# A change to a kernel

A Trainium2 kernel in raw Bass. Each change is traced through the code before it is run; then its result is given, and at the end why.

## The inputs

From the reference program:

~~~python
D_MODEL = 1024
BATCH = 1
SEQ = 512
DEPTH = 2
D_CONV = D_MODEL
CONV_WIDTH = 3
RET_HEADS = 4
RET_QK_DIM = 128
RET_V_DIM = 256
RET_QK = RET_HEADS * RET_QK_DIM
RET_V = RET_HEADS * RET_V_DIM
CHUNK = 128
ROPE_BASE = 10000.0
D_FF = 4 * D_MODEL
EPS = 1e-6
MAX_START = 1024
IN_SIZES = (D_CONV, D_CONV, D_CONV, RET_QK, RET_QK, RET_V, RET_V, D_MODEL, D_MODEL)
D_IN = 3 * D_CONV + 2 * RET_QK + 2 * RET_V + 2 * D_MODEL
DEPTH_2 = 1
GRID_W = 64
CTX_LEN = 256
N_MIXERS = 2
N_MOD = 6
NORM_EPS = 1e-6
NA_HEADS = 16
NA_HEAD_DIM = D_MODEL // NA_HEADS
NA_WIN_H = 8
NA_WIN_W = 16
HY_FILTER_WIDTH = 64
HY_EMB_DIM = 33
HY_BANDS = (HY_EMB_DIM - 1) // 2
HY_SHORT_WIDTH = 3
HY_DECAY_TARGET = 1e-2
HY_SHORT_DECAY_PCT = 0.3
HY_LONG_DECAY_PCT = 1.5
D_FF_2 = 2816
FFN_CONV_WIDTH = 3
_drawn_inputs = setup_inputs
def setup_inputs(seed=0):
    out = dict(first_inputs(seed))
    for name, value in second_inputs(seed + 1).items():
        if name != "x":
            out[name + "_2"] = value
    return out
def setup_inputs(seed=0):
    import zlib
    import numpy as np
    out = dict(_drawn_inputs(seed))
    spreads = {}
    factors = {'ret_norm': 6.576,
     'norm_final': 2.727,
     'l0_norm1_2': 7.842,
     'l0_na_q_gain_2': 8.0,
     'l0_na_k_gain_2': 8.0,
     'l0_na_rpb_2': 8.0,
     'l0_ffn_conv_b_2': 31.567,
     'l0_norm2_2': 8.0}
    for name, (base, spread) in spreads.items():
        noise = np.random.default_rng([zlib.crc32(name.encode()), seed]).standard_normal(out[name].shape)
        drawn = base * np.exp(spread * noise) if base else spread * noise
        out[name] = __import__('jax').numpy.asarray(drawn.astype(out[name].dtype))
    for name, factor in factors.items():
        out[name] = (out[name] * factor).astype(out[name].dtype)
    return out
~~~

## The kernel

This version passes the check below. Parts that the changes do not touch are left out, as marked.

~~~python
from contextlib import ExitStack
import numpy as np
import concourse.bass as bass
from concourse import mybir
F32 = mybir.dt.float32
F32R = mybir.dt.float32r
I32 = mybir.dt.int32
ACT = mybir.ActivationFunctionType
ALU = mybir.AluOpType
AX_X = mybir.AxisListType.X
P = 128
D = 1024
DT = D // P
S = 512
DEPTH = 2
EPS = 1e-6
RING = 4
BLK = DT * P
LOW_COLS = 2 * P
RH, RQK, RV = 4, 128, 256
TOK = S // P
ROPE_BASE = 10000.0
FF = 4 * D
FF_GROUPS = FF // D
V_WIDE = 512
# ... lines 26 to 31 left out
O_JOBS = DT
JOB_V = 0
JOB_QK = JOB_V + V_JOBS
JOB_G = JOB_QK + QK_JOBS
# ... lines 36 to 38 left out
EARLY_G = 2
JOB_O = JOB_MIX + PAIR_JOBS
JOB_FF = JOB_O + O_JOBS
FF_GROUP_JOBS = 2 * DT
LAYER_JOBS = JOB_FF + FF_GROUPS * FF_GROUP_JOBS
# ... lines 44 to 50 left out
TILE_FF = TILE_H2 + DT
LAYER_TILES = TILE_FF + FF_GROUPS * DT
# ... lines 53 to 61 left out
MOD_ORDER = [t for g in range(FF_GROUPS) for t in
             [g * MOD_CTX + s for s in range(MOD_CTX)] + [2 * DT + g * MOD_REST + s for s in range(MOD_REST)]]
MOD_ORDER += range(2 * DT + FF_GROUPS * MOD_REST, MOD_TILES)
CTX = 256
GRID_W, GRID_H = 64, S // 64
NH, HD = 16, 64
WIN = 16
# ... lines 69 to 79 left out
HEAD_KEYS = S + CTX
# ... lines 81 to 86 left out
VA, VB, VC, VD, VE, VX0, VX1 = range(7)
# ... lines 88 to 93 stand in the diff
FF2_T = FF2 // P
FF2_GROUPS = [8, 8, 6]
ATT_JOB = DEPTH * LAYER_JOBS
ATT_ROUND = ATT_JOB // RING
ATT_JOBS = 3 * TILES
WO_JOB = ATT_JOB + ATT_JOBS
# ... lines 100 to 106 left out
PAR_NORM2 = PAR_NORM1 + DT
PAR_RET = PAR_NORM2 + DT
PAR_CONV = PAR_RET + DT
PAR_LAYER = PAR_CONV + 3 * DT
# ... lines 111 to 114 left out
PAR_KG = PAR_QG + 1
# ... lines 116 to 121 left out
PARAMS = -(-(PAR_COND + 2 * DT) // 8) * 8
# ... lines 123 to 129 left out
def build(nc, x, ctx_in, weights, mod_weights, params, positions, decay, key_mask, rpb, block_ones, ident, out):
    ROUNDS = weights.shape[0] // RING
    X_PARTS, X_PART = DT // 2, 2
    LATE = 2
    ctx = ExitStack()
    with ctx:
        sem = lambda name: ctx.enter_context(nc.semaphore(name))
        KB = 1024
        base = -(-nc.sbuf_base // 64) * 64
        def at(name, offset, shape, dt=F32):
            return nc.alloc_sbuf_tensor_at(name, [P, *shape], dt, offset=base + offset)
# ... lines 141 to 143 left out
        X = at("X", 0, [DT, S])
        H_hi, H_lo, Hf, Hlf = pair("H", 16 * KB)
        A_hi, A_lo, Af, Alf = pair("A", 48 * KB)
        B_hi, B_lo, Bf, Blf = pair("B", 80 * KB)
        C_hi, C_lo, Cf, Clf = pair("C", 112 * KB)
        w_raw = at("w_raw", 144 * KB, [RING, BLK])
        w_hi = at("w_hi", 160 * KB, [RING, BLK], F32R)
        w_lo = at("w_lo", 176 * KB, [RING, BLK], F32R)
        decay_sb = at("decay_sb", 192 * KB, [RH, S])
        rope = at("rope", 200 * KB, [2, S])
        par = at("par", 204 * KB, [PARAMS])
# ... lines 155 to 160 left out
        rstd = at("rstd", 207 * KB, [S])
# ... lines 162 to 164 left out
        root_of = lambda h: Alf[:, RH + h, :]
        wo_hi = at("wo_hi", 212 * KB, [BLK], F32R)
# ... lines 167 to 172 stand in the diff
        E = at("E", 104 * KB, [4, S])
        ROOT, SUMSQ = 2, 3
        SQUARES = (2, 0)
# ... lines 176 to 190 left out
        quarter = at("quarter", 211 * KB + 256, [3])
# ... lines 192 to 219 left out
        MIN, SUM, INV, IDLE = 0, 2, 4, 6
        CTX_BANK, SUM_BANK, SCORE_BANKS, TURN_BANK, OUT_BANK = 2, 3, (4, 5), 6, 7
        ps = ctx.enter_context(nc.psum_tensor("ps", [P, 8, 512], F32))
        NORM_BANK, MOD_BANK, TOKEN_BANK = 4, 5, 6
        mod_turns = ps[:, MOD_BANK:MOD_BANK + 3, :].rearrange("p b (s n) -> p (b s) n", n=P)
        RET_BANKS, VAR_BANK = (4, 5, 1), 0
        O_BANKS = (2, 6)
        WO_BANK, SHIFT_BANK = 5, 6
        EARLY_BANKS = (0, 6)
        WARM_UP = 14
        w_loaded = [sem(f"w_loaded{q}") for q in range(RING)]
        w_hi_ready = sem("w_hi_ready")
        w_lo_ready = sem("w_lo_ready")
        jobs_done = sem("jobs_done")
        bank_free = sem("bank_free")
        tiles_ready = sem("tiles_ready")
# ... lines 236 to 287 left out
        mod_reduced = sem("mod_reduced")
# ... lines 289 to 313 left out
        turned = sem("turned")
# ... lines 315 to 320 stand in the diff
        def vector(which, m=0, who=0):
# ... lines 322 to 334 left out
        def by_tile(ap, first, count, offset=0):
# ... lines 336 to 350 left out
        def ctx_values(T):
# ... lines 352 to 357 stand in the diff
            return bass.AP(tensor=own.tensor, offset=own.offset,
                           ap=[list(own.ap[0]), [BIAS_SLOTS * BIAS_LEN - o, 2], [1, KEYS]])
        block = ctx.enter_context(nc.Block())
        @block.sync
        def _(sp):
            for j in range(X_PARTS):
                part, cols = slice(j * X_PART, (j + 1) * X_PART), slice(0, BLK)
                if j == 0:
                    sp.dma_start(X[:, 0, :], x[:, 0, :]).then_inc(first_tile_loaded, 16)
                    sp.dma_start(w_raw[:, 0, 0:V_WIDE], weights[0][:, 0:V_WIDE]).then_inc(first_weights_loaded, 16)
                    part, cols = slice(1, X_PART), slice(V_WIDE, BLK)
                sp.dma_start(X[:, part, :], x[:, part, :]).then_inc(x_loaded[j], 16)
                sp.dma_start(w_raw[:, j, cols], weights[j][:, cols]).then_inc(w_loaded[j], 16)
                if j == 1:
                    sp.dma_start(z_pos[:, :], positions).then_inc(positions_loaded, 16)
            def load_rounds(first, last):
                with sp.Fori(first, last) as i:
# ... lines 375 to 385 stand in the diff
                    sp.dma_start(toeplitz[:, head % 2, :], rpb[head + 2]).then_inc(toep_loaded[head % 2], 16)
            for n in range(ATT_JOB, ATT_JOB + 2 * RING - 1):
                load(n)
# ... lines 389 to 408 left out
        def _(pool):
            def low(n, q, hi=None, lo=None, first=False):
                if hi is None:
                    hi, lo = w_hi[:, q, :], w_lo[:, q, :]
                pool.wait_ge(w_hi_ready, n + 1)
                for c in range(V_WIDE if first else 0, BLK, LOW_COLS):
                    last = nc.gpsimd.tensor_tensor(lo[:, c:c + LOW_COLS], w_raw[:, q, c:c + LOW_COLS],
                                                   hi[:, c:c + LOW_COLS].bitcast(F32), ALU.subtract)
                last.then_inc(w_lo_ready, 1)
            def low_rounds(first, last):
# ... lines 419 to 424 stand in the diff
                core = L * LAYER_JOBS + JOB_G + EARLY_G + RING - 1
                low_rounds(L * LAYER_JOBS // RING + (L == 0), core // RING)
                for n in range(core // RING * RING, core):
                    low(n, n % RING)
                for h in range(RH):
                    pool.wait_ge(o_copied, L * RH + (h + 1))
                    nc.gpsimd.tensor_tensor(Alf[:, h, :], Alf[:, h, :], Alf[:, RH + h, :],
# ... lines 432 to 438 stand in the diff
                pool.wait_ge(toep_loaded[head % 2], (head // 2 + 1) * 16)
# ... lines 440 to 442 left out
                for kind in range(3):
# ... lines 444 to 446 left out
                    last = nc.gpsimd.tensor_tensor(
# ... lines 448 to 464 left out
                low(WO_JOB + RING + q, q)
# ... lines 466 to 474 stand in the diff
                pe.wait_ge(bank_free, n + 1)
                for k in range(kt):
                    if tiles is not None:
                        pe.wait_ge(tiles_ready, tiles + (k + 1))
                    mm = product(ps[:, q if bank is None else bank, :], (w_hi[:, q, k * P:(k + 1) * P], w_lo[:, q, k * P:(k + 1) * P]),
                                 (hi[:, k, :], lo[:, k, :]), k == 0, k == kt - 1)
                mm.then_inc(jobs_done, 1)
            def jobs(n0, count, hi, lo, tiles, kt=DT):
# ... lines 483 to 488 stand in the diff
                    if v:
                        pe.wait_ge(mod_reduced, v // 2 * FF_GROUPS)
                    for t in range(TOK):
                        nc.tensor.matmul(ps[:, TOKEN_BANK, 2 * t:2 * t + 2], E[:, SUMSQ, t * P:(t + 1) * P],
# ... lines 493 to 499 left out
            def first_products():
# ... lines 501 to 505 left out
                pe.wait_ge(tiles_ready, 1)
                for t in range(TOK):
                    nc.tensor.matmul(ps[:, t, :], H_lo[:, 0, t * P:(t + 1) * P], w_hi[:, 0, 0:V_WIDE],
                                     start=False, stop=False)
                pe.wait_ge(first_low, 1)
# ... lines 511 to 516 stand in the diff
                    if i == 1:
                        pe.wait_ge(rt_ready, 2 * L + 1)
                        if L:
                            pe.wait_ge(mod_read, L)
                    for q in range(RING):
                        if i == 0 and q == (2 if L else 3):
                            norm_sum(2 * L, True)
                        halves = L == 0 and i == 0 and q < 2
# ... lines 525 to 595 left out
            for L in range(DEPTH):
# ... lines 597 to 608 left out
                with pe.Fori(0, PAIR_JOBS // RING) as i:
                    for q in range(RING):
                        if q % 2 == 0:
                            job(n + JOB_MIX + i * RING + q, q, H_hi, H_lo, tiles + TILE_H)
                        else:
# ... lines 614 to 622 stand in the diff
                            job(ng + m, m % RING, H_hi, H_lo, tiles + TILE_H2)
                    elif L == DEPTH - 1 and g == FF_GROUPS - 1:
                        for m in range(DT):
                            job(ng + m, m % RING, H_hi, H_lo, tiles + TILE_H2)
                            if m == 4:
                                pe.wait_ge(ctx_ss_ready, 1)
                                nc.tensor.matmul(ps[:, NORM_BANK, 0:CTX], ones[:, :], ctx_sum[:, :], start=True,
# ... lines 630 to 636 stand in the diff
                    pe.wait_ge(mod_reduced, L * FF_GROUPS + g)
# ... lines 638 to 640 left out
                    for s, src in enumerate(summed):
                        mm = nc.tensor.transpose(ps[:, MOD_BANK + s // TOK, s % TOK * P:(s % TOK + 1) * P], src,
                                                 ident_sb[:, :])
                    mm.then_inc(mod_used, 1)
# ... lines 645 to 931 left out
        def _(act):
# ... lines 933 to 935 left out
            def ahead(r, q):
                s = (q + RING - 1) % RING
                m = r if q == 0 else r + 1
                if isinstance(m, int) and m >= ROUNDS:
                    return
                act.wait_ge(w_loaded[s], (m + 1) * 16)
                act.wait_ge(jobs_done, m * RING + (s + 1))
                nc.scalar.activation(w_hi[:, s, :], w_raw[:, s, :], ACT.Copy).then_inc(w_hi_ready, 1)
            def ahead_at(n):
                ahead(n // RING if n % RING == RING - 1 else n // RING - 1, (n + 1) % RING)
            def phase(r0, rounds, epilogue=None, per_body=1):
                with act.Fori(0, rounds // per_body) as i:
                    for s in range(per_body * RING):
                        r, q = r0 + i * per_body + s // RING, s % RING
                        ahead(r, q)
                        if epilogue is not None:
                            epilogue(r, i, s)
# ... lines 953 to 973 left out
            def final_parts(n, m):
                act.wait_ge(bank_free, n + m + RING + 1)
                nc.scalar.activation(E[:, SQUARES[m % 2] if m else SUMSQ, :], X[:, m, :], ACT.Square,
                                     scale=weigh_roots[:, m:m + 1]).then_inc(sq_done, 1)
                nc.scalar.activation(early[:, SQUARES1[m % 2] if m else SUM1, :], X[:, m, :], ACT.Square).then_inc(sq1_done, 1)
                nc.scalar.activation(in_columns(Hlf[:, m, :]), by_column(X[:, m, :]), ACT.Copy,
                                     scale=both_gains[:, m:m + 1]).then_inc(u_ready, 1)
            def stream_parts(n, m, base, L):
                act.wait_ge(bank_free, n + m + RING + 1)
                stream_high(m, base, L)
                nc.scalar.activation(E[:, SQUARES[m % 2] if m else SUMSQ, :], X[:, m, :], ACT.Square).then_inc(sq_done, 1)
            def norm_round(r, v, by_token=False):
                ahead(r, 0)
# ... lines 987 to 992 stand in the diff
            def ctx_high(m):
# ... lines 994 to 1032 left out
            for L in range(DEPTH):
# ... lines 1034 to 1069 left out
                for h in range(RH):
# ... lines 1071 to 1076 left out
                    nc.scalar.activation(root_of(h), ps[:, VAR_BANK, :], ACT.Sqrt, bias=eps[:, :],
                                         scale=1.0 / RV).then_inc(dev_ready, 1)
# ... lines 1079 to 1084 left out
                for m in range(O_JOBS):
                    ahead(r + (JOB_O + m) // RING, m % RING)
                    stream_parts(L * LAYER_JOBS + JOB_O, m, PAR_NORM2, L)
                for g in range(FF_GROUPS):
# ... lines 1089 to 1097 stand in the diff
                        act.wait_ge(jobs_done, ATT_JOB - FF_GROUP_JOBS + RING)
                        act.dma_start(ctx_sb[:, :, :], ctx_in).then_inc(ctx_loaded, 16)
                        for m in range(DT):
                            ahead(rg + m // RING, m % RING)
                            if m == 0:
                                act.wait_ge(ctx_loaded, 16)
                                nc.scalar.activation(ctx_sq[:, :, :], ctx_sb[:, :, :], ACT.Square).then_inc(ctx_squared, 1)
                            if m == 4:
                                act.wait_ge(ctx_ms_ready, 1)
                                nc.scalar.activation(ctx_root[:, :], ps[:, NORM_BANK, 0:CTX], ACT.Sqrt, bias=eps[:, :],
                                                     scale=1.0 / D).then_inc(ctx_rt_ready, 1)
                            if m >= 6:
                                ctx_high(m - 6)
# ... lines 1111 to 1120 stand in the diff
                                if m < 6:
                                    ctx_high(2 + m)
                                final_parts(rg * RING + DT, m)
            act.wait_ge(jobs_done, ATT_JOB + RING)
            act.wait_ge(mod_used, DEPTH * FF_GROUPS + 1)
# ... lines 1126 to 1276 left out
        def _(dve):
# ... lines 1278 to 1284 left out
            def column(base, L, m=0):
                return par[:, bass.ds(L * PAR_LAYER + m + base, 1)]
# ... lines 1287 to 1404 left out
            for L in range(DEPTH):
# ... lines 1406 to 1552 left out
                finish_stream(2 * L + 1, DT - 1, gain).then_inc(ss_ready, 1)
# ... lines 1554 to 1559 left out
                def ctx_low(m):
                    dve.wait_ge(hc_high, m + 1)
# ... lines 1562 to 1570 stand in the diff
                                V.tensor_reduce(ctx_sum[:, :], ctx_sq[:, :, :].rearrange("p k t -> p t k"), AX_X,
                                                ALU.add).then_inc(ctx_ss_ready, 1)
                            if context and s == 5:
                                dve.wait_ge(ctx_rt_ready, 1)
                                V.reciprocal(ctx_root[:, :], ctx_root[:, :])
                                fence()
                            if context and s >= 6:
                                ctx_block(s - 6)
                            job_done(rg + i + s // RING, q)
                            V.tensor_tensor(E[:, q % 2, :], ps[:, q, :], rstd[:, :], ALU.mult).then_inc(bank_free, 1)
                            fence()
# ... lines 1582 to 1587 stand in the diff
                    sums = [(0, MOD_GROUP, mod_w[:, :, 0:P])]
                    if L == 0:
# ... lines 1590 to 1599 left out
                def ff_down(rg, g):
                    last_group = g == FF_GROUPS - 1
                    gain = lambda m: column(PAR_NORM1 + m, L + 1)
                    for m in range(DT):
                        step = mod_step(g, m)
# ... lines 1605 to 1610 stand in the diff
                            if m < 6:
# ... lines 1612 to 1618 left out
                    if last_group and L == DEPTH - 1:
                        finish_last(DT - 1)
                    elif last_group:
# ... lines 1622 to 1629 stand in the diff
                    reduced = V.tensor_reduce(by_tile(mod, first, MOD_GROUP), mod_turns[:, 0:MOD_GROUP, :], AX_X, ALU.add)
# ... lines 1631 to 1633 left out
                    reduced.then_inc(mod_reduced, 1)
# ... lines 1635 to 1637 left out
                if L == 0:
                    own = by_tile(mod_ctx, 0, 2 * DT)
                    V.tensor_tensor(own, own, by_tile(par, 0, 2 * DT, PAR_BCTX), ALU.add).then_inc(mod_read, 1)
# ... lines 1641 to 1820 left out
            for g, kt in enumerate(FF2_GROUPS):
# ... lines 1822 to 1851 left out
                for i in range(DT // RING):
                    for q in range(RING):
# ... lines 1854 to 1856 left out
                        for half in range(2 if very_last else 1):
                            cols = slice(half * S // 2, (half + 1) * S // 2) if very_last else slice(0, S)
                            add = V.scalar_tensor_tensor(out=X[:, m, cols], in0=ps[:, q, cols], scalar=vector(G2, m),
# ... lines 1860 to 1872 left out
    at = 3 * DT
# ... lines 1874 to 1878 left out
    both = lambda *parts: np.stack(parts, 1).reshape(-1, P, D)
# ... lines 1880 to 1910 left out
        first = np.clip(qc - WIN // 2, 0, GRID_W - WIN)[:, None]
# ... lines 1912 to 1924 left out
    half = RQK // 2
# ... lines 1926 to 1964 left out
~~~

## The check

Each version is built for the chip and then run in the instruction-level simulator with its race detector on. The run must end, and the outputs must be finite and agree with the reference within bounds. A version can fail by a data race, a semaphore race, a deadlock, NaN or inf, wrong values, a read of memory that it has not written, or a refusal by the build. The simulator fills memory that was never written with NaN and refuses most reads of bytes that still belong to an earlier tile.

## Change 1, to the kernel above

~~~diff
--- before.py
+++ after.py
@@ -88,6 +88,16 @@
 CHUNK_COLS = [[KEYS, KEYS + P, 64, 0], [KEYS, KEYS + P, 0, 128], [KEYS, KEYS + P, 128, 0], [KEYS, KEYS + P, 64, 128]]
 SHARED_V = [VB, VD]
 OWN_V = [[(VA, slice(0, 64)), (VC, slice(0, P))], [(VC, slice(0, P)), (VE, slice(64, P))]]
+FAST = ((0, 1), (0, 2), (0, 3), (1, 1), (1, 2))
+FAST_JOBS = {L * LAYER_JOBS + JOB_FF + g * FF_GROUP_JOBS + 2 * j: (L, g, j)
+             for L, g in FAST for j in range(DT // 2)}
+PAIR_OF = {n: i for i, n in enumerate(sorted(FAST_JOBS))}
+HALF_T = S // 2
+HALF_K = DT // 2
+T1, T2, T3, T4 = range(4)
+PIECES = ("A11", "S3", "S2", "S4", "A12", "S1", "A22")
+PLACE = {"A11": 0, "S3": 1, "S2": 2, "S4": 3, "A12": 4, "S1": 6, "A22": 7}
+READY_ORDER = (1, 0, 3, 2, 5, 4, 7, 6)
 MASKED = 1e30
 BIG = 3e38
 FF2 = 2816
@@ -167,6 +177,13 @@
         wo_lo = at("wo_lo", 216 * KB, [BLK], F32R)
         w5_hi = at("w5_hi", 48 * KB, [BLK], F32R)
         w5_lo = at("w5_lo", 52 * KB, [BLK], F32R)
+        set_hi = at("set_hi", 160 * KB, [2 * RING, V_WIDE], F32R)
+        set_lo = at("set_lo", 176 * KB, [2 * RING, V_WIDE], F32R)
+        set_lo_f = at("set_lo_f", 176 * KB, [2 * RING, V_WIDE])
+        T_hi = at("T_hi", 112 * KB, [4, HALF_K, HALF_T], F32R)
+        T_lo = at("T_lo", 128 * KB, [4, HALF_K, HALF_T], F32R)
+        T_lo_f = at("T_lo_f", 128 * KB, [4, HALF_K, HALF_T])
+        kept = at("kept", 108 * KB, [2, HALF_T])
         shift_parts = at("shift_parts", 220 * KB, [DT, 2], F32R)
         up_shift = at("up_shift", 220 * KB + 64, [2])
         turns = at("turns", 128 * KB, [2, S])
@@ -315,6 +332,20 @@
         pt_ready = sem("pt_ready")
         weighed = sem("weighed")
         o_split = sem("o_split")
+        piece_summed = {piece: sem(f"{piece}_summed") for piece in ("S1", "S2", "S3", "S4")}
+        piece_high = {piece: sem(f"{piece}_high") for piece in PIECES if piece != "A22"}
+        piece_low = {piece: sem(f"{piece}_low") for piece in PIECES if piece != "A22"}
+        piece_used = {piece: sem(f"{piece}_used") for piece in PIECES if piece != "S4"}
+        first_copied = sem("first_copied")
+        second_kept = sem("second_kept")
+        third_kept = sem("third_kept")
+        quarters_added = sem("quarters_added")
+        diff_ready = sem("diff_ready")
+        diff_scaled = sem("diff_scaled")
+        t_whole = sem("t_whole")
+        t_high = sem("t_high")
+        t_ready = sem("t_ready")
+        e_squared = sem("e_squared")
         conv_ready = sem("conv_ready")
         out_stored = sem("out_stored")
         by_group = mod[:, :].rearrange("p (g s w) -> p g s w", s=MOD_GROUP, w=2)
@@ -352,6 +383,21 @@
             return ps[:, CTX_BANK, CTX:2 * CTX] if T else ps[:, OUT_BANK, 0:CTX]
         def ctx_sums(T):
             return ps[:, CTX_BANK, CTX:2 * CTX] if T else ps[:, SUM_BANK, 0:CTX]
+        def place(piece, pair):
+            return PLACE[piece] + (2 * (pair % 2) if piece == "S4" else 0)
+        def raw_of(piece, n):
+            block, half = {"A11": (0, 0), "A12": (0, 1), "A22": (1, 1)}[piece]
+            return w_raw[:, (n + block) % RING, half * V_WIDE:(half + 1) * V_WIDE]
+        def halves(ap):
+            return ap.rearrange("p (a n) -> p a n", n=HALF_T)
+        def free_of(engine, piece, n):
+            j, i = FAST_JOBS[n][2], PAIR_OF[n]
+            if j == 0:
+                engine.wait_ge(jobs_done, n + place(piece, i) // 2 + 1)
+            elif piece == "S4":
+                engine.wait_ge(jobs_done, n + 2)
+            else:
+                engine.wait_ge(piece_used[piece], i)
         def head_bias(head, kind):
             o = (head % BIAS_SLOTS) * BIAS_LEN + kind * KEYS
             own = bias[:, o:o + KEYS]
@@ -375,11 +421,25 @@
                     for q in range(RING):
                         sp.wait_ge(w_lo_ready, i * RING + (q - RING + 1))
                         sp.dma_start(w_raw[:, q, :], weights[i * RING + q]).then_inc(w_loaded[q], 16)
+            def load(n):
+                before = n - RING
+                if before - before % 2 in PAIR_OF:
+                    if before % 2 == 0:
+                        sp.wait_ge(w_lo_ready, before + 2)
+                        sp.wait_ge(piece_summed["S1"], PAIR_OF[before] + 1)
+                else:
+                    sp.wait_ge(w_lo_ready, before + 1)
+                sp.dma_start(w_raw[:, n % RING, :], weights[n]).then_inc(w_loaded[n % RING], 16)
             sp.wait_ge(first_low, 2)
-            load_rounds(1, ATT_ROUND)
-            def load(n):
-                sp.wait_ge(w_lo_ready, n - RING + 1)
-                sp.dma_start(w_raw[:, n % RING, :], weights[n]).then_inc(w_loaded[n % RING], 16)
+            done = 1
+            for L, g in FAST:
+                start = (L * LAYER_JOBS + JOB_FF + g * FF_GROUP_JOBS) // RING + 1
+                if start > done:
+                    load_rounds(done, start)
+                for n in range(start * RING, start * RING + DT):
+                    load(n)
+                done = start + DT // RING
+            load_rounds(done, ATT_ROUND)
             def load_reach(head):
                 if head + 2 < NH:
                     sp.wait_ge(bias_ready, head + 1)
@@ -419,6 +479,23 @@
                 with pool.Fori(first, last) as i:
                     for q in range(RING):
                         low(i * RING + q, q)
+            def piece_lows(piece, n):
+                i = PAIR_OF[n]
+                s = place(piece, i)
+                whole = raw_of(piece, n) if piece[0] == "A" else set_lo_f[:, s, :]
+                if piece == "S2":
+                    pool.wait_ge(piece_summed["S4"], i + 1)
+                if piece == "A22":
+                    pool.wait_ge(w_hi_ready, n + 2)
+                else:
+                    pool.wait_ge(piece_high[piece], i + 1)
+                for c in range(0, V_WIDE, LOW_COLS):
+                    last = nc.gpsimd.tensor_tensor(set_lo[:, s, c:c + LOW_COLS], whole[:, c:c + LOW_COLS],
+                                                   set_hi[:, s, c:c + LOW_COLS].bitcast(F32), ALU.subtract)
+                if piece == "A22":
+                    last.then_inc(w_lo_ready, 2)
+                else:
+                    last.then_inc(piece_low[piece], 1)
             for n in range(RING):
                 low(n, n, first=n < 2)
             for L in range(DEPTH):
@@ -432,7 +509,25 @@
                                             ALU.add).then_inc(squares_added, 1)
                 for n in range(core, core // RING * RING + RING):
                     low(n, n % RING)
-                low_rounds(core // RING + 1, (L + 1) * LAYER_JOBS // RING)
+                done = core // RING + 1
+                for g in range(FF_GROUPS):
+                    n = L * LAYER_JOBS + JOB_FF + g * FF_GROUP_JOBS
+                    if (L, g) not in FAST:
+                        continue
+                    low_rounds(done, n // RING)
+                    for piece in ("A11", "S2", "A12", "S4", "A22"):
+                        piece_lows(piece, n)
+                    for j in range(DT // 2):
+                        m = n + 2 * j
+                        if j + 1 < DT // 2:
+                            piece_lows("A11", m + 2)
+                        if j:
+                            piece_lows("A22", m)
+                        if j + 1 < DT // 2:
+                            for piece in ("S2", "S4", "A12"):
+                                piece_lows(piece, m + 2)
+                    done = (n + DT) // RING
+                low_rounds(done, (L + 1) * LAYER_JOBS // RING)
             def head_biases(head):
                 if head < 2:
                     pool.wait_ge(bias_cleared, 1)
@@ -466,9 +561,10 @@
             low_rounds(WO_ROUND + 2, ROUNDS)
         @block.tensor
         def _(pe):
-            def product(dst, w, xs, start, stop):
+            def product(dst, w, xs, start, stop, joined=False):
                 for a, (l, r) in enumerate(((0, 0), (0, 1), (1, 0))):
-                    mm = nc.tensor.matmul(dst, w[l], xs[r], start=start and a == 0, stop=stop and a == 2)
+                    mm = nc.tensor.matmul(dst, w[l], xs[r], start=start and a == 0, stop=stop and a == 2,
+                                          skip_group_check=joined)
                 return mm
             def job(n, q, hi, lo, tiles, kt=DT, bank=None):
                 pe.wait_ge(w_lo_ready, n + 1)
@@ -483,6 +579,49 @@
                 with pe.Fori(0, count // RING) as i:
                     for q in range(RING):
                         job(n0 + i * RING + q, q, hi, lo, tiles, kt)
+            def quarter(piece, n, dst, B, start=False):
+                i = PAIR_OF[n]
+                s = place(piece, i)
+                if piece == "A22":
+                    pe.wait_ge(w_lo_ready, n + 2)
+                else:
+                    pe.wait_ge(piece_low[piece], i + 1)
+                for k in range(HALF_K):
+                    cols = slice(k * P, (k + 1) * P)
+                    mm = product(dst, (set_hi[:, s, cols], set_lo[:, s, cols]), B(k), start and k == 0, k == HALF_K - 1, True)
+                if piece == "S4":
+                    mm.then_inc(jobs_done, 2)
+                else:
+                    mm.then_inc(piece_used[piece], 1)
+            def fast_pair(n, part):
+                i, q = PAIR_OF[n], n % RING
+                left, right = slice(0, HALF_T), slice(HALF_T, S)
+                B11 = lambda k: (H_hi[:, k, left], H_lo[:, k, left])
+                B21 = lambda k: (H_hi[:, HALF_K + k, left], H_lo[:, HALF_K + k, left])
+                B22 = lambda k: (H_hi[:, HALF_K + k, right], H_lo[:, HALF_K + k, right])
+                T = lambda t: lambda k: (T_hi[:, t, k, :], T_lo[:, t, k, :])
+                c11, c21 = ps[:, q, left], ps[:, q, right]
+                c12 = ps[:, q + 1, left]
+                if part == 1:
+                    pe.wait_ge(bank_free, n + 2)
+                    quarter("A11", n, c11, B11, start=True)
+                elif part == 7:
+                    quarter("S3", n, c21, T(T3))
+                elif part == 6:
+                    pe.wait_ge(first_copied, i + 1)
+                    quarter("S2", n, c12, T(T2))
+                elif part == 2:
+                    pe.wait_ge(first_copied, i + 1)
+                    quarter("A12", n, c11, B21)
+                elif part == 5:
+                    pe.wait_ge(second_kept, i + 1)
+                    quarter("S1", n, c12, T(T1))
+                elif part == 4:
+                    pe.wait_ge(quarters_added, i + 1)
+                    quarter("A22", n, c21, T(T4))
+                else:
+                    pe.wait_ge(quarters_added, i + 1)
+                    quarter("S4", n, c12, B22)
             def norm_sum(v, by_token=False):
                 pe.wait_ge(ss_ready, v + 1)
                 if by_token:
@@ -511,6 +650,18 @@
                 for t in range(TOK):
                     nc.tensor.matmul(ps[:, t, :], H_hi[:, 0, t * P:(t + 1) * P], w_lo[:, 0, 0:V_WIDE],
                                      start=False, stop=False)
+            def down_part(n, first, last, hi, lo, ready):
+                q = n % RING
+                if first == 0:
+                    pe.wait_ge(w_lo_ready, n + 1)
+                    pe.wait_ge(bank_free, n + 2 - n % 2)
+                for at in range(first, last):
+                    k = READY_ORDER[at]
+                    pe.wait_ge(tiles_ready, ready + at + 1)
+                    mm = product(ps[:, q, :], (w_hi[:, q, k * P:(k + 1) * P], w_lo[:, q, k * P:(k + 1) * P]),
+                                 (hi[:, k, :], lo[:, k, :]), at == 0, at == DT - 1)
+                if last == DT:
+                    mm.then_inc(jobs_done, 1)
             def value_jobs(L, n0, tiles):
                 pe.wait_ge(bank_free, n0 + RING)
                 for i in range(V_JOBS // RING):
@@ -614,9 +765,34 @@
                             job(n + JOB_MIX + i * RING + q, q, B_hi, B_lo, tiles + TILE_BZ)
                 jobs(n + JOB_O, O_JOBS, A_hi, A_lo, tiles + TILE_MIX)
                 for g in range(FF_GROUPS):
-                    hi, lo = ((A_hi, A_lo), (C_hi, C_lo))[g % 2]
+                    hi, lo = (C_hi, C_lo) if (L, g) == (DEPTH - 1, FF_GROUPS - 1) else (A_hi, A_lo)
                     ng = n + JOB_FF + g * FF_GROUP_JOBS
-                    if g == 0:
+                    ready = tiles + TILE_FF + g * DT
+                    if (L, g) in FAST:
+                        if g == 1:
+                            pe.wait_ge(t_ready, 4 * (L + 1))
+                        pairs = [ng + 2 * j for j in range(DT // 2)]
+                        for j, m in enumerate(pairs):
+                            fast_pair(m, 1)
+                            fast_pair(m, 7)
+                            if j:
+                                fast_pair(m - 2, 4)
+                            fast_pair(m, 6)
+                            if j:
+                                fast_pair(m - 2, 3)
+                            fast_pair(m, 5 if j == DT // 2 - 1 else 2)
+                            fast_pair(m, 2 if j == DT // 2 - 1 else 5)
+                        fast_pair(pairs[-1], 4)
+                        fast_pair(pairs[-1], 3)
+                        down_part(ng + DT, 0, 6, hi, lo, ready)
+                        down_part(ng + DT + 1, 0, 6, hi, lo, ready)
+                        down_part(ng + DT, 6, DT, hi, lo, ready)
+                        down_part(ng + DT + 1, 6, DT, hi, lo, ready)
+                        for m in range(2, DT):
+                            if m == 2:
+                                pe.wait_ge(bank_free, ng + DT + m + 2)
+                            job(ng + DT + m, m % RING, hi, lo, None)
+                    elif g == 0:
                         job(ng, 0, H_hi, H_lo, tiles + TILE_H2)
                         norm_sum(2 * L + 1)
                         for m in range(1, DT):
@@ -630,7 +806,8 @@
                                                  stop=True).then_inc(ctx_ms_ready, 1)
                     else:
                         jobs(ng, DT, H_hi, H_lo, tiles + TILE_H2)
-                    jobs(ng + DT, DT, hi, lo, tiles + TILE_FF + g * DT)
+                    if (L, g) not in FAST:
+                        jobs(ng + DT, DT, hi, lo, ready)
                     pe.wait_ge(mod_summed, L * FF_GROUPS + g + 1)
                     if L == 0 and g == 0:
                         pe.wait_ge(ident_loaded, 16)
@@ -987,6 +1164,106 @@
                 root(v, rstd[:, :], by_token)
                 for q in range(1, RING):
                     ahead(r, q)
+            def piece_highs(piece, n):
+                i = PAIR_OF[n]
+                s = place(piece, i)
+                if piece[0] == "A":
+                    block = n + (piece[1] == "2")
+                    act.wait_ge(w_loaded[block % RING], (block // RING + 1) * 16)
+                    free_of(act, piece, n)
+                    whole = raw_of(piece, n)
+                else:
+                    act.wait_ge(piece_summed[piece], i + 1)
+                    whole = set_lo_f[:, s, :]
+                high = nc.scalar.activation(set_hi[:, s, :], whole, ACT.Copy)
+                if piece == "A22":
+                    high.then_inc(w_hi_ready, 2)
+                else:
+                    high.then_inc(piece_high[piece], 1)
+            def copy_first(n):
+                q = n % RING
+                act.wait_ge(piece_used["A11"], PAIR_OF[n] + 1)
+                nc.scalar.activation(ps[:, q + 1, 0:HALF_T], ps[:, q, 0:HALF_T], ACT.Copy).then_inc(first_copied, 1)
+            def keep_second(n):
+                i = PAIR_OF[n]
+                act.wait_ge(piece_used["S2"], i + 1)
+                if i:
+                    act.wait_ge(quarters_added, i)
+                nc.scalar.activation(kept[:, 0, :], ps[:, n % RING + 1, 0:HALF_T], ACT.Copy).then_inc(second_kept, 1)
+            def keep_third(n):
+                i = PAIR_OF[n]
+                act.wait_ge(piece_used["S3"], i + 1)
+                if i:
+                    act.wait_ge(quarters_added, i)
+                nc.scalar.activation(kept[:, 1, :], ps[:, n % RING, HALF_T:S], ACT.Copy).then_inc(third_kept, 1)
+            def squares_of(n, t):
+                i, m = PAIR_OF[n], 2 * FAST_JOBS[n][2] + t
+                act.wait_ge(bank_free, n + RING + 2 - t)
+                nc.scalar.activation(Alf[:, m, :], E[:, t, :], ACT.Square)
+                nc.scalar.activation(A_hi[:, m, :], E[:, t, :], ACT.Square).then_inc(e_squared, 1)
+            def block_high(n, last_pair=None):
+                s = n % RING
+                act.wait_ge(w_loaded[s], (n // RING + 1) * 16)
+                if last_pair is None:
+                    act.wait_ge(jobs_done, n + 1 + (s == 2))
+                else:
+                    act.wait_ge(piece_used["S3"], PAIR_OF[last_pair] + 1)
+                nc.scalar.activation(w_hi[:, s, :], w_raw[:, s, :], ACT.Copy).then_inc(w_hi_ready, 1)
+            def fast_up(n0):
+                for j in range(DT // 2):
+                    n = n0 + 2 * j
+                    more = j + 1 < DT // 2
+                    copy_first(n)
+                    if j:
+                        piece_highs("S1", n)
+                    if more:
+                        piece_highs("A11", n + 2)
+                    keep_third(n)
+                    if more:
+                        piece_highs("S3", n + 2)
+                    if j:
+                        piece_highs("A22", n)
+                    if not more:
+                        block_high(n0 + DT, n)
+                    if j:
+                        squares_of(n - 2, 1)
+                    keep_second(n)
+                    if more:
+                        piece_highs("S2", n + 2)
+                        piece_highs("S4", n + 2)
+                    if j:
+                        squares_of(n - 2, 0)
+                    if more:
+                        piece_highs("A12", n + 2)
+                last = n0 + DT - 2
+                block_high(n0 + DT + 1)
+                squares_of(last, 1)
+                squares_of(last, 0)
+                block_high(n0 + DT + 2)
+            def down_high(n0, m, L, g):
+                if m + 3 < DT:
+                    block_high(n0 + m + 3)
+                elif (L, g + 1) in FAST:
+                    first = n0 + DT
+                    for piece in (("A11", "S3"), ("S2", "S4"), ("A12",))[m - 5]:
+                        piece_highs(piece, first)
+                    if m == DT - 1:
+                        piece_highs("S1", first)
+                        piece_highs("A22", first)
+                else:
+                    block_high(n0 + m + 3)
+            def scaled_halves(L):
+                gain = lambda k: par[:, PAR_NORM2 + L * PAR_LAYER + k:PAR_NORM2 + L * PAR_LAYER + k + 1]
+                for k in range(HALF_K):
+                    last = nc.scalar.activation(T_lo_f[:, T3, k, :], X[:, k, HALF_T:S], ACT.Copy, scale=gain(k))
+                last.then_inc(diff_scaled, 1)
+                act.wait_ge(diff_ready, L + 1)
+                for k in range(HALF_K):
+                    last = nc.scalar.activation(T_lo_f[:, T1, k, :], T_lo_f[:, T1, k, :], ACT.Copy, scale=gain(k))
+                last.then_inc(diff_scaled, 1)
+            def t_highs(L, t):
+                act.wait_ge(t_whole, 3 * L + (2, 2, 1, 3)[t])
+                nc.scalar.activation(T_hi[:, t, :, :], T_lo_f[:, t, :, :], ACT.Copy).then_inc(t_high, 1)
             def first_high(q):
                 act.wait_ge(w_loaded[q], 16)
                 nc.scalar.activation(w_hi[:, q, :], w_raw[:, q, :], ACT.Copy).then_inc(w_hi_ready, 1)
@@ -1089,9 +1366,14 @@
                     rg = r + (JOB_FF + g * FF_GROUP_JOBS) // RING
                     act.wait_ge(mod_used, L * FF_GROUPS + g + 1)
                     act.dma_start(mod_w[:, :, :], mod_weights[L * FF_GROUPS + g]).then_inc(mod_loaded, 16)
-                    if g == 0:
+                    if (L, g) in FAST:
+                        fast_up(rg * RING)
+                    elif g == 0:
                         norm_round(rg, 2 * L + 1)
-                        phase(rg + 1, DT // RING - 1)
+                        scaled_halves(L)
+                        for q in range(RING):
+                            ahead(rg + 1, q)
+                            t_highs(L, (T3, T1, T2, T4)[q])
                     elif L == DEPTH - 1 and g == FF_GROUPS - 1:
                         act.wait_ge(both_ready, 1)
                         nc.scalar.activation(weigh_roots[:, :], both_gains[:, DT:2 * DT], ACT.Sqrt).then_inc(weights_ready, 1)
@@ -1111,10 +1393,11 @@
                     else:
                         phase(rg, DT // RING)
                     if g < FF_GROUPS - 1:
-                        phase(rg + DT // RING, DT // RING)
+                        for m in range(DT):
+                            down_high(rg * RING + DT, m, L, g)
                     else:
                         for m in range(DT):
-                            ahead(rg + (DT + m) // RING, m % RING)
+                            down_high(rg * RING + DT, m, L, g)
                             if L < DEPTH - 1:
                                 stream_parts(rg * RING + DT, m, PAR_NORM1, L + 1)
                             else:
@@ -1562,9 +1845,43 @@
                     V.scalar_tensor_tensor(out=HC_lo[:, m, :], in0=HC_lo_f[:, m, :], scalar=vector(SH1, m, 1),
                                            in1=HC_hi[:, m, :].bitcast(F32), op0=ALU.add,
                                            op1=ALU.subtract).then_inc(hc_ready, 1)
-                def ff_up(rg, hi, lo, lo_f, context=False):
-                    with dve.Fori(0, 1 if context else DT // RING) as i:
-                        for s in range(DT if context else RING):
+                def t_diffs():
+                    V.tensor_tensor(T_lo_f[:, T1, :, :], X[:, 0:HALF_K, HALF_T:S], X[:, 0:HALF_K, 0:HALF_T],
+                                    ALU.subtract).then_inc(diff_ready, 1)
+                def t_sums(t):
+                    dve.wait_ge(diff_scaled, 2 * L + (1 if t == T3 else 2))
+                    fence()
+                    half = slice(0, HALF_T) if t == T4 else slice(HALF_T, S)
+                    for k in range(HALF_K):
+                        last = V.scalar_tensor_tensor(out=T_lo_f[:, t, k, :], in0=X[:, HALF_K + k, half],
+                                                      scalar=column(PAR_NORM2 + HALF_K + k, L),
+                                                      in1=T_lo_f[:, {T3: T3, T2: T1, T4: T2}[t], k, :],
+                                                      op0=ALU.mult, op1=ALU.subtract)
+                    last.then_inc(t_whole, 1)
+                def t_lows(t):
+                    dve.wait_ge(t_high, 4 * L + (2, 3, 1, 4)[t])
+                    V.tensor_tensor(T_lo[:, t, :, :], T_lo_f[:, t, :, :], T_hi[:, t, :, :].bitcast(F32),
+                                    ALU.subtract).then_inc(t_ready, 1)
+                def t_step(s):
+                    if s == 0:
+                        t_diffs()
+                    elif s == 1:
+                        t_sums(T3)
+                    elif s == 2:
+                        t_sums(T2)
+                        t_lows(T3)
+                    elif s == 3:
+                        t_sums(T4)
+                        t_lows(T1)
+                    elif s == 5:
+                        t_lows(T2)
+                    elif s == 6:
+                        t_lows(T4)
+                def ff_up(rg, hi, lo, lo_f, context=False, opening=False):
+                    with dve.Fori(0, 1 if context or opening else DT // RING) as i:
+                        for s in range(DT if context or opening else RING):
+                            if opening:
+                                t_step(s)
                             q, m = s % RING, i * RING + s
                             if context and s == 2:
                                 dve.wait_ge(ctx_squared, 1)
@@ -1582,6 +1899,85 @@
                             V.scalar_tensor_tensor(out=lo_f[:, m, :], in0=E[:, q % 2, :], scalar=0.0, in1=E[:, q % 2, :],
                                                    op0=ALU.max, op1=ALU.mult)
                             split(lo_f[:, m, :], hi[:, m, :], lo[:, m, :])
+                def sum_of(piece, n):
+                    i = PAIR_OF[n]
+                    s = place(piece, i)
+                    a11, a12 = (w_raw[:, n % RING, h * V_WIDE:(h + 1) * V_WIDE] for h in range(2))
+                    a21, a22 = (w_raw[:, (n + 1) % RING, h * V_WIDE:(h + 1) * V_WIDE] for h in range(2))
+                    if piece == "S3":
+                        for b in range(n, n + 2):
+                            dve.wait_ge(w_loaded[b % RING], (b // RING + 1) * 16)
+                    else:
+                        fence()
+                    free_of(dve, piece, n)
+                    a, b, op = {"S3": (a11, a21, ALU.subtract), "S2": (a22, set_lo_f[:, place("S3", i), :], ALU.subtract),
+                                "S4": (a12, set_lo_f[:, place("S2", i), :], ALU.subtract),
+                                "S1": (a21, a22, ALU.add)}[piece]
+                    V.tensor_tensor(set_lo_f[:, s, :], a, b, op).then_inc(piece_summed[piece], 1)
+                def sum_low(piece, n):
+                    i = PAIR_OF[n]
+                    s = place(piece, i)
+                    dve.wait_ge(piece_high[piece], i + 1)
+                    V.tensor_tensor(set_lo[:, s, :], set_lo_f[:, s, :], set_hi[:, s, :].bitcast(F32),
+                                    ALU.subtract).then_inc(piece_low[piece], 1)
+                def add_quarters(n):
+                    i, q = PAIR_OF[n], n % RING
+                    c21, c12, c22 = ps[:, q, HALF_T:S], ps[:, q + 1, 0:HALF_T], ps[:, q + 1, HALF_T:S]
+                    dve.wait_ge(third_kept, i + 1)
+                    dve.wait_ge(piece_used["S1"], i + 1)
+                    V.tensor_tensor(c22, c12, kept[:, 1, :], ALU.add)
+                    V.tensor_tensor(c21, c21, kept[:, 0, :], ALU.add).then_inc(quarters_added, 1)
+                def fast_out(n, t):
+                    q = n % RING
+                    if t:
+                        fence()
+                        dve.wait_ge(piece_used["A22"], PAIR_OF[n] + 1)
+                    else:
+                        dve.wait_ge(jobs_done, n + 2 + RING)
+                    V.scalar_tensor_tensor(out=halves(E[:, t, :]), in0=ps[:, q:q + 2, t * HALF_T:(t + 1) * HALF_T],
+                                           scalar=0.0, in1=halves(rstd[:, :]), op0=ALU.max,
+                                           op1=ALU.mult).then_inc(bank_free, 1)
+                def fast_low(n, t):
+                    m = 2 * FAST_JOBS[n][2] + t
+                    dve.wait_ge(e_squared, 2 * PAIR_OF[n] + 2 - t)
+                    V.tensor_tensor(A_lo[:, m, :], Alf[:, m, :], A_hi[:, m, :].bitcast(F32),
+                                    ALU.subtract).then_inc(tiles_ready, 1)
+                def fast_up(n0):
+                    for j in range(DT // 2):
+                        n = n0 + 2 * j
+                        more = j + 1 < DT // 2
+                        if j:
+                            add_quarters(n - 2)
+                            sum_of("S1", n)
+                        if more:
+                            sum_of("S3", n + 2)
+                        if j:
+                            sum_low("S1", n)
+                            fast_out(n - 2, 1)
+                        if more:
+                            sum_of("S2", n + 2)
+                            sum_of("S4", n + 2)
+                            sum_low("S3", n + 2)
+                        if j:
+                            fast_out(n - 2, 0)
+                            fast_low(n - 2, 1)
+                            fast_low(n - 2, 0)
+                    last = n0 + DT - 2
+                    add_quarters(last)
+                    fast_out(last, 1)
+                    fast_out(last, 0)
+                    fast_low(last, 1)
+                    fast_low(last, 0)
+                def first_pair(n, m):
+                    if m == 4:
+                        sum_of("S3", n)
+                    elif m == 5:
+                        sum_of("S2", n)
+                        sum_of("S4", n)
+                        sum_low("S3", n)
+                    elif m == 7:
+                        sum_of("S1", n)
+                        sum_low("S1", n)
                 def mod_step(g, k):
                     if k == 0:
                         dve.wait_ge(mod_loaded, (L * FF_GROUPS + g + 1) * 16)
@@ -1605,6 +2001,8 @@
                         if m == DT - 1:
                             step.then_inc(mod_summed, 1)
                         add_to_stream(rg + m // RING, m // RING, m % RING)
+                        if (L, g + 1) in FAST:
+                            first_pair((rg + DT // RING) * RING, m)
                         if not last_group:
                             fence()
                         elif L == DEPTH - 1:
@@ -1622,8 +2020,12 @@
                         finish_stream(2 * L + 2, DT - 1, gain).then_inc(ss_ready, 1)
                 for g in range(FF_GROUPS):
                     rg = r + (JOB_FF + g * FF_GROUP_JOBS) // RING
-                    ff_up(rg, *((A_hi, A_lo, Alf) if g % 2 == 0 else (C_hi, C_lo, Clf)),
-                          context=L == DEPTH - 1 and g == FF_GROUPS - 1)
+                    very_last = (L, g) == (DEPTH - 1, FF_GROUPS - 1)
+                    if (L, g) in FAST:
+                        fast_up(rg * RING)
+                    else:
+                        ff_up(rg, *((C_hi, C_lo, Clf) if very_last else (A_hi, A_lo, Alf)),
+                              context=very_last, opening=g == 0)
                     ff_down(rg + DT // RING, g)
                     dve.wait_ge(mod_used, L * FF_GROUPS + g + 2)
                     first = (L * FF_GROUPS + g) * MOD_GROUP
~~~

### Trace

1. Hunks in order.
- Constants: `FAST` (five groups), `FAST_JOBS`, `PAIR_OF` (0..19), `PLACE`, `READY_ORDER`.
- Aliases: `set_hi` and `set_lo`/`set_lo_f` over `w_hi`/`w_lo` (8 half slots); `T_hi`/`T_lo` over C; `kept` over `E[:, 2]` (104 KB + 4 KB).
- New semaphores `piece_*`, `first_copied`, `second_kept`, `third_kept`, `quarters_added`, `t_*`, `e_squared`.
- Helpers `place`, `raw_of`, `halves`, `free_of`.
- Sync: `load` gains waits for fast pairs.
- Pool: `piece_lows` and its loop.
- PE: `product(joined)`, `quarter`, `fast_pair`, `down_part`; A holds every group's hidden tiles but the last.
- ACT: piece highs, PSUM copies, squares, `block_high`, `down_high`, `scaled_halves`, `t_highs`.
- DVE: `t_*`, `sum_of`, `sum_low`, `add_quarters`, `fast_out`, `fast_low`, `first_pair`.

2. Is the algebra right? S3=a11−a21, S2=a22−S3, S1=a21+a22, S4=a12−S2; T3=B22−B12, T1=B12−B11, T2=B22−T1, and T4=B21−T2, the negative of Winograd's T4. c11=P1+P2. c12 runs P1, +P6 (U2, kept 0), +P5 (U4), +P3, giving C12. c21=P7 (kept 1), +U2, then +a22·(B21−T2) = U3−P4, giving C21. c22=U4+P7=U3+P5=C22. All four quarters agree, given the host packing of the weights, whose lines are left out.

3. Do the written-bits allow it? Part 1 with `start=True` clears bank q; part 7 without start finds c21's bits clear and overwrites, and part 4 later accumulates on DVE's data. Bank q+1 gets no start: part 6 must accumulate on ACT's copy. The Trainium skill, PSUM — Partial Sum Buffer, states that engine writes leave the bits alone and a matmul adds where an earlier matmul set them. The preceding `job` wrote all 512 columns of banks 1 and 3, and no fast part clears them, so the add happens.

4. Bank sharing, pair 0 (banks 0, 1). PE part 7 writes `c21` in bank 0 with only `piece_low["S3"]` as wait. ACT `copy_first` waits on `piece_used["A11"]` only and reads `ps[:, q, 0:HALF_T]` of bank 0. Nothing orders the two: part 7 follows part 1 at once, and the copy starts at part 1's completion. Columns differ (256..511 against 0..255), but the same page says any two engines on one bank and quadrant collide even at disjoint columns. Likewise `keep_third` (waits `piece_used["S3"]`) reads bank 0 right while part 2 (waits `first_copied`, `piece_low["A12"]`) writes bank 0 left. Both are unordered same-bank pairs on every pair; whether the detector tracks banks or bytes the Trainium skill does not say.

5. More of the same: `add_quarters` writes `c22` in bank q+1 after `piece_used["S1"]`; for the last pair part 2 runs after part 5 and writes bank q left while DVE adds into `c21` of bank q right, with no wait on `piece_used["A12"]`. `fast_out(n, 1)` reads right halves after `piece_used["A22"]` while part 3 writes `c12` in bank q+1 left. The design treats half banks as independent throughout.

6. Does anything order the byte overlap of part 4 on `c21` with `keep_third`? `quarters_added` comes after `third_kept`; closed. Part 3 overwrites `c12`, read by the first add of `add_quarters`; the increment sits on the second add only, later in DVE's FIFO queue. `kept` rewrites wait `quarters_added >= i`; for `i` at a group start that is met by the earlier group.

7. Counter offsets. `job` waits `bank_free >= n+1` and `job_done`-style waits use `+RING`, so `jobs_done` and `bank_free` both start RING ahead: `jobs_done >= n+1` means job n−4 is done. `free_of` with j=0: slot `place//2` was used by job n−4+place//2 only if n%RING=0, which `rg * RING` gives; the wait `n + place//2 + 1` matches. S4 for j≥1 alternates places 3 and 5 and waits `jobs_done >= n+2`, jobs n−4, n−3 done, i.e. part 3 of pair j−2. For j=1, place 5 is slot 2, job n0−2; the wait with n=n0+2 is n0+4, job n0−1 done. Closed.

8. Part 1 waits `bank_free >= n+2`: both `fast_out` of pair j−2. On PE, part 3 of pair j−2 is issued in trip j−1, before. DVE trip j−1 runs `fast_out(n−2, 0)` after `sum_low("S3")`, needing ACT `piece_highs("S3", n+2)` after `keep_third`; those depend on parts 1 and 7 of trip j−1. No cycle.

9. Cycle test on ACT trip j: `piece_highs("A22", n)` waits `piece_used["A22"] >= i`, part 4 of pair j−1, which waits `quarters_added` (DVE first in trip j, needs part 5 of j−1) and `w_lo_ready`, whose A22 low pool issues in trip j−1. `squares_of(n−2,1)` waits `bank_free >= n−2+5`, first `fast_out` of the pair; matches order t=1, 0. `keep_second` waits part 6, which needs `piece_low["S2"]`, issued a trip before. Pool `S2` waits `piece_summed["S4"]`, protecting S4's read of `set_lo_f`. S2's read of S3's `set_lo_f` precedes `sum_low("S3")` on DVE with the `fence()` of S4 between.

10. Last pair, `block_high(n0+8, n)` writes slot 0 (A11, S3 places) after `piece_used["S3"]`; part 1 precedes part 7 in PE order. It needs `load(n0+8)`: before=n0+4, waits `w_lo_ready >= n0+6` (A22 low of pair 2, pool trip 2) and S1 of pair 2. Met. `block_high(n0+9)` waits `jobs_done >= n0+10`, pair 2 done; slot 1 holds S2 (place 2) and S4 of even pairs (place 3). Part 6 of pair 3 reads place 2; PE order in trip 3 is part 6, then part 3 of pair 2, so that increment covers it. `block_high(n0+10)` waits n0+12, all done; slot 3 waits n0+12 too.

11. Odd `load` of a fast pair has no wait; it follows the even load, whose waits cover a21, a22 readers S3, S2, S1 and A22. A12/S4 readers of the even slot: pool lows of A12 and S4 precede A22's low. Closed.

12. `squares_of` writes `Alf` then `A_hi`; `fast_low` waits `e_squared`. E[:, t] rewrite in the next `fast_out` follows `fast_low` of the prior pair. A's overwrite follows the previous down jobs through `bank_free` chains and PE order. `READY_ORDER` matches `fast_low` order 1, 0. `t_whole` order T3, T2, T4 and `t_high` order T3, T1, T2, T4 match their tuples; `t_highs(T1)` waits 2 so T2's read is done, and `t_lows(T2)` follows T4's sum with fences. `t_diffs` reads X and writes C bytes; its ordering rests on left-out lines.

13. Legality: ACT and DVE write fp32 to PSUM, DVE takes one PSUM input each; `in0=ps[:, q:q+2, ...]` spans two banks as a read, which is allowed.

14. Weighing. Algebra, bits and counts close; no deadlock was found. The open point is step 4: PE writing one half of a bank while ACT reads the other, certain in overlap on the first fast pair, with further cases in step 5. If the detector goes by bank, that is met first; if by bytes, the riskiest access is `c12` accumulation, closed by the set bits of step 3. The forecast leans to the bank conflict.

Verdict before the run: it fails with a data race (chance of passing: 40 in 100).

### Result

The version failed with a data race.

~~~text
PsumBankConflict: PSUM bank conflict (core 0): Activation READ(ps) and the earlier PE WRITE(ps) both use PSUM bank 0, partitions 0-31, and nothing orders them: the earlier instruction is PE instruction #2698 and engine Activation is only synchronized with PE instructions through #2686.
Prior Instruction I-3610 :  PE Matmult out=[dt.float32@ps_set+256:[[4096, 128], [1, 256]]] in=[dt.float32r@T_hi_89_set+2816:[[4096, 128], [1, 256]], dt.float32r@set_lo_87_set+896:[[4096, 128], [1, 128]]] start_tensor_calc=False stop_tensor_calc=True tile_size=(128, 128) tile_position=(0, 0)  update:S[S3_used]++1
Current Instruction I-12722 : ACT Activation wait:S[A11_used]>=1 out=[dt.float32@ps_set+512:[[4096, 128], [1, 256]]] in=[dt.float32@ps_set:[[4096, 128], [1, 256]], 0, 1, 0] func=ActivationFunctionType.Copy  update:S[first_copied]++1
~~~

## Trying a fix

Step 4 found it: the earlier write, PE #2698 on `ps_set+256`, is part 7, and the Activation read is `copy_first`, released by `A11_used`. A repair that keeps these halves in shared banks must order every engine switch per bank, including `keep_third` against part 2 and step 5's `add_quarters` and `fast_out`.

~~~diff
--- before.py
+++ after.py
@@ -612,5 +612,5 @@
                     quarter("S2", n, c12, T(T2))
                 elif part == 2:
-                    pe.wait_ge(first_copied, i + 1)
+                    pe.wait_ge(third_kept, i + 1)
                     quarter("A12", n, c11, B21)
                 elif part == 5:
@@ -1183,5 +1183,5 @@
             def copy_first(n):
                 q = n % RING
-                act.wait_ge(piece_used["A11"], PAIR_OF[n] + 1)
+                act.wait_ge(piece_used["S3"], PAIR_OF[n] + 1)
                 nc.scalar.activation(ps[:, q + 1, 0:HALF_T], ps[:, q, 0:HALF_T], ACT.Copy).then_inc(first_copied, 1)
             def keep_second(n):
@@ -1927,4 +1927,5 @@
                     dve.wait_ge(piece_used["S1"], i + 1)
                     V.tensor_tensor(c22, c12, kept[:, 1, :], ALU.add)
+                    dve.wait_ge(piece_used["A12"], i + 1)
                     V.tensor_tensor(c21, c21, kept[:, 0, :], ALU.add).then_inc(quarters_added, 1)
                 def fast_out(n, t):
@@ -1932,7 +1933,5 @@
                     if t:
                         fence()
-                        dve.wait_ge(piece_used["A22"], PAIR_OF[n] + 1)
-                    else:
-                        dve.wait_ge(jobs_done, n + 2 + RING)
+                    dve.wait_ge(jobs_done, n + 2 + RING)
                     V.scalar_tensor_tensor(out=halves(E[:, t, :]), in0=ps[:, q:q + 2, t * HALF_T:(t + 1) * HALF_T],
                                            scalar=0.0, in1=halves(rstd[:, :]), op0=ALU.max,
~~~

`copy_first` now follows part 7, part 2 follows `keep_third`, the `c21` addition follows part 2, and both `fast_out` reads follow part 3. Each new wait counts work that its producer issues without needing the waiter, so no cycle appears. Part 7 leaves `c11` and its bits alone. The remaining risk is a second fault behind the first, likely where `t_diffs` reuses C bytes under left-out ordering, or in accumulation onto copied PSUM data. Chance of passing: 66 in 100.

The patched version passed the check.

The patched version passed and was not run on a chip. The run confirms that no same-bank pair remains unordered for the detector and that values, including those accumulated onto copied PSUM data, stay within bounds. The four edits ran together, so none is proven alone. The patch cures the fault and keeps the fast pairs. It gives up overlaps: `copy_first` beside part 7, `keep_third` beside part 2 outside a group's last pair, `fast_out(n, 1)` beside part 3, and the last pair's `c21` addition beside part 2. In place of the `fast_out` edit, part 3 could wait on `bank_free` for `fast_out(n, 1)`; that was not run.

## Why change 1 failed

Two engines must be ordered per PSUM bank and 32-partition quadrant, not per address. The Trainium skill page "PSUM — Partial Sum Buffer" states this and reports collisions at disjoint columns, with status 1004 and wrong data for readers, so results on a chip would be at risk whenever the two overlap (not run on a chip). Before the change, `job` gave each product a whole bank, guarded by `bank_free` and `jobs_done`.

The trace in hindsight. The fourth step decided it. One claim in it is too wide: `keep_third` against part 2 is not unordered "on every pair". For the last pair of a group PE issues part 5 before part 2; part 5 waits on `second_kept`, and ACT runs `keep_second` after `keep_third`, so part 2 is ordered there. The doubt kept to the last step, whether the detector goes by bank or by bytes, is settled: the message names bank and partitions for disjoint columns. The sixth step's "overwrites" is wrong: part 3 has no `start` and finds the bits of `c12` set, so it adds to `c12`, as the second step has it; the order found there still holds. The last step's "certain in overlap" was not shown: the report says that nothing orders the two, not that they met in time. The further same-bank pairs (`keep_third` against part 2 outside a group's last pair, `add_quarters` against the last pair's part 2, `fast_out(n, 1)` against part 3) were not reported, as the run stopped first; the patched version orders all of them. Steps 2, 7 and 12 rested on left-out lines: weight packing, the starting values of `jobs_done` and `bank_free`, and the ordering of `t_diffs`. The failing run stopped at the first fast pair (`A11_used` >= 1), after layer 0's `t_diffs` but before any output was compared, so it tested them only in part; the patched version, which keeps those lines, passed with them.

To carry over. When a raw Bass change packs several matmul outputs into column halves of one PSUM bank, list for each bank every PE write and every ACT or DVE access, and require an order by semaphore, direct or through a chain, between each pair on different engines that shares a 32-partition quadrant; disjoint columns do not separate them.
